# A change to a kernel

A Trainium2 kernel in raw Bass. Each change is traced through the code before it is run; then its result is given, and at the end why.

## The inputs

From the reference program:

~~~python
D_MODEL = 1024
BATCH = 1
SEQ = 512
DEPTH = 2
DEC_BATCH = 1
DEC_SEQ = 512
PAST_LEN = 128
N_META = 16
N_MIXERS = 2
N_ATTN_LAYERS = (DEPTH + 1) // 2
N_SSD_LAYERS = DEPTH // 2
EPS = 1e-6
MLA_HEADS = 16
QK_NOPE_DIM = 64
QK_ROPE_DIM = 32
QK_HEAD_DIM = QK_NOPE_DIM + QK_ROPE_DIM
V_HEAD_DIM = 64
Q_LORA_RANK = 384
KV_LORA_RANK = 256
ROPE_BASE = 10000.0
Q_BLOCK = 128
D_INNER = 2 * D_MODEL
SSD_HEAD_DIM = 64
SSD_HEADS = D_INNER // SSD_HEAD_DIM
SSD_GROUPS = 4
HEADS_PER_GROUP = SSD_HEADS // SSD_GROUPS
D_STATE = 128
D_CONV = 5
CONV_DIM = D_INNER + 2 * SSD_GROUPS * D_STATE
CHUNK = 128
META_PAD = CHUNK - N_META
FFN_HIDDEN = -(-8 * D_MODEL // (3 * 256)) * 256
kernel_name = 'hybrid_mla_ssd_encoder'
~~~

The reference program's inputs, by name, type and shape:

~~~text
x_prompt: float32 [1, 512, 1024]
x_sample: float32 [1, 512, 1024]
meta_tokens: float32 [16, 1024]
mix_norm: float32 [2, 1024]
ffn_norm: float32 [2, 1024]
mla_w_in: float32 [1, 1024, 672]
mla_q_norm: float32 [1, 384]
mla_kv_norm: float32 [1, 256]
mla_w_q_up: float32 [1, 384, 1536]
mla_w_kv_up: float32 [1, 256, 2048]
mla_q_head_norm: float32 [1, 96]
mla_k_head_norm: float32 [1, 96]
mla_w_out: float32 [1, 1024, 1024]
ssd_w_in: float32 [1, 1024, 5184]
ssd_conv_w: float32 [1, 5, 3072]
ssd_conv_b: float32 [1, 3072]
ssd_dt_bias: float32 [1, 2, 32]
ssd_a_log: float32 [1, 2, 32]
ssd_d: float32 [1, 32]
ssd_norm: float32 [1, 2048]
ssd_w_out: float32 [1, 2048, 1024]
ffn_w_gate: float32 [2, 1024, 2816]
ffn_w_up: float32 [2, 1024, 2816]
ffn_w_down: float32 [2, 2816, 1024]
final_norm: float32 [1024]
~~~

## The kernel

This version passes the check below. Parts that the changes do not touch are left out, as marked.

~~~python
import math
from contextlib import ExitStack, contextmanager
import numpy as np
import concourse.bass as bass
from concourse import mybir
F32 = mybir.dt.float32
F32R = mybir.dt.float32r
I32 = mybir.dt.int32
ALU = mybir.AluOpType
ACT = mybir.ActivationFunctionType
AX_X = mybir.AxisListType.X
AX_XY = mybir.AxisListType.XY
P = 128
D_MODEL = 1024
N_META = 16
SEQ = 512
NSEQ = 2
L = N_META + SEQ
T = NSEQ * L
# ... lines 20 to 22 left out
NB = 3
NT = T // NB
CB = NC // NB
KD = D_MODEL // P
EPS = 1e-6
HEADS, NOPE, ROPE, VD = 16, 64, 32, 64
QK = NOPE + ROPE
PAIRS = HEADS // 2
Q_RANK, KV_RANK = 384, 256
KQ, KKV = Q_RANK // P, KV_RANK // P
D_INNER, GROUPS, D_STATE, D_CONV, SHEADS, SP_ = 2048, 4, 128, 5, 32, 64
CONV_TILES = (D_INNER + 2 * GROUPS * D_STATE) // P
Z_TILES = D_INNER // P
TILES_PER_GROUP = Z_TILES // GROUPS
# ... lines 37 to 45 left out
WINS = WIN + NSEQ
HALF = 4
# ... lines 48 to 52 left out
CW = 106
KB = 5
KW = NSEQ * KB
QHALF = L // 2
# ... lines 57 to 63 stand in the diff
U_OUT = KD
U_FFN = F_TILES * 3
U_DT = 1
# ... lines 67 to 76 left out
def unit_qk(p):
    return U0_PAIR + 3 * (p // 2) + 2 * (p % 2)
def unit_v(g):
    return U0_PAIR + 3 * g + 1
# ... lines 81 to 90 left out
NCOLS = _n
C_IDENT, C_PAIR, C_UPPER, C_LOWER, C_ONES, C_STRICT_LOWER, C_STRICT_UPPER, C_MASK = (P * k for k in range(8))
B_FFN1, B_LAST = 1, 1
# ... lines 94 to 100 stand in the diff
        self.seen, self.made, self.running = {}, {}, []
    def _value(self, which, sem):
        n = (self.seen, self.made)[which].get(sem.name, 0)
# ... lines 104 to 107 left out
    def want(self, sem, k=1):
        self.seen[sem.name] = self.seen.get(sem.name, 0) + k
        return self._value(0, sem)
    def ahead(self, sem, k=1):
        return self._value(0, sem) + k
    def adds(self, sem, k=1):
        self.made[sem.name] = self.made.get(sem.name, 0) + k
        return k
# ... lines 116 to 133 left out
def banks(ap):
    return ap.rearrange("p (b n) -> p b n", b=NB)
def seqs(ap):
    return ap.rearrange("p (s n) -> p s n", s=NSEQ)
# ... lines 138 to 163 stand in the diff
    return w // CPS * L + N_META + w % CPS * CK if w < WIN else (w - WIN) * L
def real(ap):
    return seqs(ap)[:, :, N_META:]
def encoder(nc, tensors):
    base = ExitStack()
    def sem(name):
        return base.enter_context(nc.semaphore(name))
    def sb(name, shape, dt=F32, stack=None):
        return (stack or base).enter_context(nc.sbuf_tensor(name, shape, dt))
# ... lines 173 to 179 left out
    Whi = [sb(f"Whi{s}", [P, BLK, P], F32R) for s in range(2)]
    Wlo = [sb(f"Wlo{s}", [P, BLK, P], F32R) for s in range(2)]
    H = sb("H", [P, KD, T])
# ... lines 183 to 189 stand in the diff
    RT = sb("RT", [P, 3, WINS])
    KS = sb("KS", [CW, 2, KW])
    SMAX = sb("SMAX", [CW, NSEQ, KB])
    ident = const[:, C_IDENT:C_IDENT + P]
    ident_ch = const[0:CH, C_IDENT:C_IDENT + CH]
    pair_sum = const[:, C_PAIR:C_PAIR + P]
    upper = const[:, C_UPPER:C_UPPER + P]
    lower = const[:, C_LOWER:C_LOWER + P]
    strict_lower = const[:, C_STRICT_LOWER:C_STRICT_LOWER + P]
    is_meta = upper[:, N_META - 1:N_META]
    one = const[:, C_ONES:C_ONES + 1]
# ... lines 201 to 203 left out
    def col(name, k=0, n=1):
        return cols[:, COLS[name] + k:COLS[name] + k + n]
    def stat(k):
        return STAT[:, k, :]
    def tok(k, n=1):
        return TOK[:, k, :] if n == 1 else TOK[:, k:k + n, :]
    low = ExitStack()
    Uhi, Ulo = sb("Uhi", [P, KD, T], F32R, low), sb("Ulo", [P, KD, T], F32R, low)
    with ExitStack() as s:
        Chi, Clo = sb("Chi", [P, KQ + KKV, T], F32R, s), sb("Clo", [P, KQ + KKV, T], F32R, s)
        KR = [sb(f"KR{h}", [P, T], F32, s) for h in range(2)]
        with ExitStack() as s2:
            SSQ = [sb(f"SSQ{k}", [P, T], F32, s2) for k in range(2)]
            CF = [sb(f"CF{k}", [P, T], F32, s2) for k in range(2)]
        with ExitStack() as s2:
# ... lines 219 to 225 stand in the diff
        Ohi, Olo = sb("Ohi", [P, KD, T], F32R, s), sb("Olo", [P, KD, T], F32R, s)
    with ExitStack() as s:
        GATE, SILU, HID = (sb(n, [P, T], F32, s) for n in ("GATE", "SILU", "HID"))
        HIDhi, HIDlo = sb("HIDhi", [P, F_STEP, T], F32R, s), sb("HIDlo", [P, F_STEP, T], F32R, s)
# ... lines 230 to 259 left out
    with ExitStack() as s:
        STF, STB = sb("STF", [P, CPS, GC], F32, s), sb("STB", [P, CPS - 1, GC], F32, s)
# ... lines 262 to 269 left out
    LHS = [LHS0, LHS1]
    TA, TB = ([t[:, k * GC:(k + 1) * GC] for k in range(2)] for t in (SQ, SS))
    KX = RMS[:, 0:GC]
# ... lines 273 to 278 stand in the diff
        return PS[at:at + parts, NB * b:NB * b + NB, 0:n]
    def by_head(ap):
        return ap.rearrange("p (h n) -> p h n", h=HPG)
# ... lines 282 to 295 left out
    w_full = [sem(f"w_full{s}") for s in range(2)]
# ... lines 297 to 300 left out
    vec_steps, act_steps, pool_steps = sem("vec_steps"), sem("act_steps"), sem("pool_steps")
# ... lines 302 to 304 left out
    hi_ready, u_ready = sem("hi_ready"), sem("u_ready")
    sq_full, sq_free, sum_ready = sem("sq_full"), sem("sq_free"), sem("sum_ready")
    stat_full, row_ready = sem("stat_full"), sem("row_ready")
    scan_free = sem("scan_free")
# ... lines 309 to 318 stand in the diff
    out_ready, out_done = sem("out_ready"), sem("out_done")
    yc_ready, ys_ready, xt_full, xt_taken = (sem(n) for n in ("yc_ready", "ys_ready", "xt_full", "xt_taken"))
    xt_out, bc_out = ([sem(f"{n}{k}") for k in range(2)] for n in ("xt_out", "bc_out"))
# ... lines 322 to 338 left out
    def _(sp):
# ... lines 340 to 344 left out
        def load_z(group, q):
            u, v = V_Z + group * TILES_PER_GROUP, V_Z + group * TILES_PER_GROUP + q
            sp.wait_ge(w_full[v % 2], c.want(w_full[v % 2]))
# ... lines 348 to 351 left out
        def load_out(n):
            v, u = V_OUT + n, U0_SSD_OUT + n // (NSEQ * CPS) * CPS + n % CPS // 2
            sp.wait_ge(w_full[v % 2], c.want(w_full[v % 2]))
            at = n % 2 * HALF * P
# ... lines 356 to 358 left out
        def load_groups(i):
            g, s, k = i // NSEQ, i % NSEQ, i % 2
            cs, at = slice(s * CPS, (s + 1) * CPS), s * L + N_META
# ... lines 362 to 445 left out
        with sp.Fori(0, U_FFN // 2) as i, \
# ... lines 447 to 449 left out
            for k in range(2):
                s = (V_FFN1 + k) % 2
                sp.wait_ge(w_full[s], c.want(w_full[s]))
                load(i * 2 + (U0_FFN1 + k), s)
    @block.gpsimd
    def _(pool):
        c = Counts()
        def split(s, loads=1):
            pool.wait_ge(raw_full[s], c.want(raw_full[s], 16 * loads))
            pool.wait_ge(w_free[s], c.want(w_free[s]))
            pool.tensor_tensor(Whi[s][:], Wraw[s][:], ones.unsqueeze(1).broadcast_to([P, BLK, P]), ALU.mult)\
                .then_inc(pool_steps, c.adds(pool_steps))
            pool.wait_ge(pool_steps, c.given(pool_steps))
            pool.tensor_tensor(Wlo[s][:], Wraw[s][:], Whi[s][:].bitcast(F32), ALU.subtract)\
                .then_inc(w_full[s], c.adds(w_full[s]))
        def split_units(u0, n):
            per = {pool_steps: 2, w_full[0]: 1, w_full[1]: 1}
            with pool.Fori(0, n // 2) as i, \
# ... lines 468 to 470 left out
                for k in range(2):
                    split((u0 + k) % 2)
            if n % 2:
# ... lines 474 to 484 stand in the diff
                                   ones.unsqueeze(1).broadcast_to([P, 2 * KKV, P]), ALU.mult)\
                    .then_inc(pool_steps, c.adds(pool_steps))
# ... lines 487 to 497 stand in the diff
        def low_part(n):
            s = (V_OUT + n) % 2
            pool.wait_ge(raw_full[s], c.want(raw_full[s], 16))
            pool.wait_ge(whi_ready, n + 1)
            pool.tensor_tensor(Wlo[s][:], Wraw[s][:], Whi[s][:].bitcast(F32), ALU.subtract)\
                .then_inc(w_full[s], c.adds(w_full[s]))
# ... lines 504 to 527 left out
        def other_terms(n):
            i, k = divmod(n, CPS)
            if k < CPS - 1:
                pool.wait_ge(o_taken, READS * i + 2 * k + 2)
                pool.tensor_tensor(TA[n % 2], TA[n % 2], TB[n % 2], ALU.add).then_inc(pool_steps, c.adds(pool_steps))
# ... lines 533 to 560 left out
    def _(pe):
        c = Counts()
        now = {"slot": None, "release": None}
        def mm(out, lhsT, rhs, start=True, stop=True):
            ins = pe.matmul(out, lhsT, rhs, start=start, stop=stop, skip_group_check=True)
            if now["release"] is not None:
                ins.then_inc(w_free[now["release"]], c.adds(w_free[now["release"]]))
                now["release"] = None
            return ins
# ... lines 570 to 583 left out
        def real_product(out, blocks, Xhi, Xlo, kts, at, ready=None):
# ... lines 585 to 636 left out
        def wait_prep(*use):
            if PREP[use]:
                pe.wait_ge(prep_taken, PREP[use])
# ... lines 640 to 642 left out
        prepared = PS[:, A_PREP:A_PREP + NB, 0:NT]
        pieces = [(w, lo, min(hi, key_start(w) + CW)) for w in range(KW)
# ... lines 645 to 657 stand in the diff
                now["release"] = now["slot"]
        def project_v(g, part):
            s = unit_v(g) % 2
            if part == 0:
                pe.wait_ge(w_full[s], c.want(w_full[s]))
            wait_prep("v", g, part)
            for w in range(6 * part, (6, KW)[part]):
                i = w - 6 * part
                for kt in range(KKV):
                    for p, (Xs, W) in enumerate(((Chi, Whi), (Chi, Wlo), (Clo, Whi))):
                        ins = mm(PS[0:CW, A_PREP + i // 2, i % 2 * 2 * P:(i % 2 + 1) * 2 * P],
                                 Xs[:, KQ + kt, key_start(w):key_start(w) + CW], W[s][:, kt:2 * KKV:KKV, :],
                                 start=(kt == 0 and p == 0), stop=(kt == KKV - 1 and p == 2))
            ins.then_inc(prep_full, 1)
# ... lines 672 to 678 stand in the diff
            pe.wait_ge(q_squared, x + 1)
            wait_stats("q", x)
            sums_by_part(A_STAT, 0, SQ, mask((M_QE, M_QO)[x % 2])).then_inc(stats_full, 1)
        def spread(factor):
# ... lines 683 to 685 left out
            ins.then_inc(prep_full, 1)
        def spread_keys(x):
            pe.wait_ge(ks_ready, x // 2 + 1)
            wait_prep("ks", x)
            spread(KS[:, x % 2, :])
        def spread_queries(x):
            pe.wait_ge(qs_ready, x + 1)
            wait_prep("qs", x)
            spread(TOK[:, K_QS, :])
        def block_scores(x, s, b):
# ... lines 696 to 705 stand in the diff
            pe.wait_ge(prep_taken, PREP["max", x, s, KB - 1] + 1)
            wait_stats("max", x, s)
            pe.transpose(PS[0:KB, A_STAT, 0:CW], SMAX[:, s, :], ident[0:CW, 0:CW]).then_inc(stats_full, 1)
        def scores(t):
            m, b = divmod(t, KB)
# ... lines 711 to 713 left out
            if t % PER_HEAD == 0:
                pe.wait_ge(k_lo, x + 1)
                pe.wait_ge(q_lo, x + 1)
            if b == 0 and h == 0:
                pe.wait_ge(stats_taken, STATS["max", x, s] + 1)
            at = key_start(KB * s + b)
            of = slice(s * L + h * QHALF, s * L + (h + 1) * QHALF)
# ... lines 721 to 723 left out
            mm(out, KLO[x % 2][:, at:at + CW], QHI[x % 2][:, of], start=False, stop=False)
            mm(out, MINUS[:], SHIFT[:, m // 2 % SHIFTS, h * QHALF:(h + 1) * QHALF], start=False).then_inc(sc_full, 1)
        def outputs(t):
            m, b = divmod(t, KB)
            x, s = m // 4, m // 2 % 2
# ... lines 729 to 736 stand in the diff
                      PT[:, t % PROBS, :], start=(b == 0), stop=(b == KB - 1), skip_group_check=True).then_inc(pv_done, 1)
# ... lines 738 to 747 stand in the diff
        for j in range(-1, HEADS):
            nxt, after = j + 1, j + 2
            for i in range(PER_HEAD):
                t = j * PER_HEAD + i
# ... lines 752 to 782 stand in the diff
            outputs(t)
        now["slot"] = None
# ... lines 785 to 789 left out
        def feed_forward(u0, b0, meta):
# ... lines 791 to 818 left out
            sums_by_token(0, SS, one).then_inc(stat_full, c.adds(stat_full))
# ... lines 820 to 890 left out
        def cumulative_sums():
# ... lines 892 to 895 left out
            at = (WINS + NSEQ) * SHEADS
# ... lines 897 to 1072 left out
    def _(act):
# ... lines 1074 to 1086 left out
        def take_rms(b):
# ... lines 1088 to 1090 left out
            act.sem_inc(grp_free[b], 1)
            act.sem_inc(rms_ready, 1)
        act.dma_start(cols[:], cols_d).then_inc(const_in, 16)
        act.dma_start(const[:], const_d).then_inc(const_in, 16)
        for k in range(KD):
            act.dma_start(H[:, k, :], x_d[k]).then_inc(x_in[k], 16)
        act.dma_start(trig_k, trig_d[2]).then_inc(trig_in, 16)
        for s in (*w_free, *grp_free):
            act.sem_inc(s, 1)
        act.wait_ge(const_in, c.want(const_in, 16 * 2))
        gain_and_squares("mix0", lambda k: act.wait_ge(x_in[k], c.want(x_in[k], 16)))
        for m in range(KQ + KKV):
# ... lines 1103 to 1106 left out
            act.activation(banks(CF[b][:]), group(b), ACT.Copy).then_inc(act_steps, c.adds(act_steps))
            act.wait_ge(act_steps, c.given(act_steps))
            act.sem_inc(grp_free[b], 1)
            gain = col("q_norm", m) if m < KQ else col("kv_norm", m - KQ)
            act.activation(Chi[:, m, :], CF[b][:], ACT.Copy, scale=gain).then_inc(hi_ready, c.adds(hi_ready))
# ... lines 1112 to 1114 left out
        act.activation(banks(CF[1][:]), group(1), ACT.Copy).then_inc(act_steps, c.adds(act_steps))
        act.wait_ge(act_steps, c.given(act_steps))
        act.sem_inc(grp_free[1], 1)
        act.wait_ge(sum_ready, c.want(sum_ready))
        act.activation(SQ[:], CF[1][:], ACT.Square).then_inc(rope_sq, c.adds(rope_sq))
        act.wait_ge(to_scalar[0], c.want(to_scalar[0]))
        act.activation(banks(KR[0][NOPE:P, :]), group(0, parts=P - NOPE, at=NOPE), ACT.Copy)\
            .then_inc(act_steps, c.adds(act_steps))
# ... lines 1123 to 1126 left out
        for k in range(2):
            act.dma_start(trig_q[:, k, :], trig_d[k]).then_inc(trig_in, 16)
        act.activation(SHIFT[:].rearrange("p s l -> p (s l)"), one.broadcast_to([P, SHIFTS * L]), ACT.Copy, scale=0.0)\
# ... lines 1130 to 1146 stand in the diff
                act.wait_ge(q_hi, x)
                act.wait_ge(q_lo, x)
            act.activation(banks(QR[:]), prepared, ACT.Copy).then_inc(prep_taken, 1)
            act.wait_ge(prep_taken, PREP["q", x] + 1)
            if x:
                act.wait_ge(stats_full, STATS["q", x - 1] + 1)
            act.activation(SQ[:], QR[:], ACT.Square).then_inc(q_squared, 1)
        def high_k(x):
            act.wait_ge(prep_taken, PREP["ks", x] + 1)
            if x >= 2:
                act.wait_ge(sc_full, (x - 1) * PER_HEAD)
            act.activation(KHI[x % 2][:], SS[:], ACT.Copy).then_inc(k_hi, 1)
        def high_q(x):
            act.wait_ge(prep_taken, PREP["qs", x] + 1)
            act.activation(QHI[x % 2][:], QR[:], ACT.Copy).then_inc(q_hi, 1)
        def exponentials_of(t):
            act.wait_ge(sc_full, t + 1)
# ... lines 1164 to 1170 stand in the diff
            for i in range(PER_HEAD):
# ... lines 1172 to 1188 stand in the diff
        for k in range(KD):
            act.dma_start(H[:, k, :], x_d[k]).then_inc(x_in[k], 16)
        gain_and_squares("ffn0", lambda k: act.wait_ge(h_ready, c.want(h_ready)))
        def feed_forward(b, n):
# ... lines 1193 to 1196 left out
            def split(k):
                act.wait_ge(hid_ready, c.want(hid_ready))
                act.activation(HIDhi[:, k, 0:n], HID[:, 0:n], ACT.Copy).then_inc(hid_hi, c.adds(hid_hi))
# ... lines 1200 to 1213 left out
        act.wait_ge(hi_ready, c.given(hi_ready))
        for k in range(KD):
            act.dma_start(saved_d[k], H[:, k, :]).then_inc(h_saved, 16)
        act.wait_ge(to_scalar[1], c.want(to_scalar[1]))
        act.activation(banks(XC[0:2 * SHEADS, :]), group(1, parts=2 * SHEADS), ACT.Copy)\
            .then_inc(act_steps, c.adds(act_steps))
        act.wait_ge(act_steps, c.given(act_steps))
        act.sem_inc(grp_free[1], 1)
        act.sem_inc(dt_raw, 1)
        act.wait_ge(to_scalar[0], c.want(to_scalar[0]))
        act.activation(real(RMS[:]), real_group(0), ACT.Copy).then_inc(act_steps, c.adds(act_steps))
        act.activation(seqs(RMS[:])[:, :, 0:N_META],
                       PS[:, NSEQ, 0:NSEQ * N_META].rearrange("p (s n) -> p s n", s=NSEQ), ACT.Copy)\
            .then_inc(act_steps, c.adds(act_steps))
# ... lines 1228 to 1318 left out
        def high_rows(r, j):
# ... lines 1320 to 1322 left out
            act.activation(YThi[:, j, :], PS[:, (4, 6, 7, 4)[j], :], ACT.Copy,
                           scale=col("ssd_norm", r // NSEQ * TILES_PER_GROUP + j)).then_inc(t_hi, 1)
# ... lines 1325 to 1367 left out
    def _(vec):
# ... lines 1369 to 1404 left out
        def part_sum(bank, k, n=1):
            ap = PS[0:CW, bank, k * KW:(k + n) * KW]
            return ap if n == 1 else ap.rearrange("p (k w) -> p k w", w=KW)
        def step(ins):
            ins.then_inc(vec_steps, c.adds(vec_steps))
            vec.wait_ge(vec_steps, c.given(vec_steps))
        def rms_factor(width):
# ... lines 1412 to 1416 left out
            vec.sem_inc(row_ready, 1)
# ... lines 1418 to 1420 left out
        for m in range(KQ + KKV):
            vec.wait_ge(hi_ready, c.want(hi_ready))
            gain = col("q_norm", m) if m < KQ else col("kv_norm", m - KQ)
            vec.scalar_tensor_tensor(Clo[:, m, :], CF[m % 2][:], gain, Chi[:, m, :].bitcast(F32),
                                     ALU.mult, ALU.subtract).then_inc(u_ready, c.adds(u_ready))
# ... lines 1426 to 1445 left out
        step(vec.scalar_tensor_tensor(tok(K_RR), part_sum(STAT_BANK, 3), 1.0 / QK, tok(K_R1SQ), ALU.mult, ALU.mult))
        vec.sem_inc(row_ready, 1)
        step(vec.tensor_scalar(tok(K_RR), tok(K_RR), EPS, None, ALU.add))
        step(vec.tensor_copy(tok(K_BV), tok(K_B)))
        for w in range(KB - 1, KW, KB):
# ... lines 1451 to 1472 stand in the diff
                ins = vec.tensor_tensor(V[g % 2][:, w0:w1, :, h * P:h * P + VD], of[:, :, :, h, :],
                                        TOK[:, K_BV, w0:w1].unsqueeze(2).unsqueeze(3).broadcast_to([CW, w1 - w0, 2, VD]),
                                        ALU.mult)
                if h:
                    ins.then_inc(prep_taken, 1)
                else:
                    ins.then_inc(vec_steps, c.adds(vec_steps))
        def key_factors(p):
            vec.wait_ge(stats_full, STATS["k", p] + 1)
            vec.tensor_tensor(tok(K_V, 2), part_sum(A_STAT, 0, 2), pairwise(K_B2), ALU.mult).then_inc(stats_taken, 1)
            vec.wait_ge(stats_taken, STATS["k", p] + 1)
            step(vec.tensor_tensor(tok(K_V, 2), tok(K_V, 2), pairwise(K_RR), ALU.add))
            rsqrt(tok(K_KF, 2), tok(K_V, 2), tok(K_TMP, 2))
# ... lines 1486 to 1491 stand in the diff
            vec.wait_ge(stats_taken, STATS["q", x] + 1)
            step(vec.tensor_scalar(tok(K_V), tok(K_V), EPS, None, ALU.add))
            if x:
                vec.wait_ge(prep_full, PREP["qs", x - 1] + 1)
            rsqrt(tok(K_QS), tok(K_V), tok(K_TMP))
            step(vec.scalar_tensor_tensor(tok(K_QS), tok(K_QS), 1.0 / math.sqrt(QK), tok(K_A), ALU.mult, ALU.mult))
            vec.sem_inc(qs_ready, 1)
        def scale_keys(x):
            vec.wait_ge(prep_full, PREP["ks", x] + 1)
            if x:
                vec.wait_ge(k_hi, x)
                vec.wait_ge(k_lo, x)
            vec.wait_ge(stats_full, STATS["k", x // 2] + 1)
            vec.tensor_tensor(banks(SS[:]), banks(KR[x % 2][:]), prepared, ALU.mult).then_inc(prep_taken, 1)
        def scale_queries(x):
            vec.wait_ge(prep_full, PREP["qs", x] + 1)
            vec.wait_ge(q_turned, x + 1)
            vec.tensor_tensor(banks(QR[:]), banks(QR[:]), prepared, ALU.mult).then_inc(prep_taken, 1)
        def low_k(x):
            vec.wait_ge(k_hi, x + 1)
            vec.tensor_tensor(KLO[x % 2][:], SS[:], KHI[x % 2][:].bitcast(F32), ALU.subtract).then_inc(k_lo, 1)
        def low_q(x):
            vec.wait_ge(q_hi, x + 1)
            vec.tensor_tensor(QLO[x % 2][:], QR[:], QHI[x % 2][:].bitcast(F32), ALU.subtract).then_inc(q_lo, 1)
        def block_maximum(x, s, b):
# ... lines 1517 to 1523 stand in the diff
            vec.wait_ge(stats_full, STATS["max", x, s] + 1)
            if n >= SHIFTS:
                vec.wait_ge(sc_full, 2 * KB * (n - SHIFTS + 1))
            whole = (KB - 1) * CW
            vec.tensor_tensor(SHIFT[0:KB, n % SHIFTS, 0:whole].rearrange("p (b q) -> p b q", q=CW),
                              PS[0:KB, A_STAT, 0:CW].unsqueeze(1).broadcast_to([KB, KB - 1, CW]),
                              ident[0:KB, 0:KB - 1].unsqueeze(2).broadcast_to([KB, KB - 1, CW]), ALU.mult)\
                .then_inc(vec_steps, c.adds(vec_steps))
            vec.tensor_tensor(SHIFT[0:KB, n % SHIFTS, whole:L], PS[0:KB, A_STAT, CW - (L - whole):CW],
                              ident[0:KB, KB - 1:KB].broadcast_to([KB, L - whole]), ALU.mult).then_inc(stats_taken, 1)
        def take_attended(m):
            x, s, h = m // 4, m // 2 % 2, m % 2
            even = x % 2 == 0
# ... lines 1537 to 1587 stand in the diff
            if final:
                ins.then_inc(vec_steps, c.adds(vec_steps))
                vec.wait_ge(vec_steps, c.given(vec_steps))
                vec.sem_inc(grp_free[b], 1)
                vec.sem_inc(h_ready, 1)
# ... lines 1593 to 1598 left out
        def feed_forward(b0, after, meta):
            b = [b0]
            n = T if meta else NSEQ * SEQ
            of = group if meta else real_group
# ... lines 1603 to 1608 left out
            def add_down(m, g, final):
# ... lines 1610 to 1612 left out
                if final:
                    ins.then_inc(vec_steps, c.adds(vec_steps))
                    vec.wait_ge(vec_steps, c.given(vec_steps))
                    vec.sem_inc(grp_free[g], 1)
                    vec.sem_inc(h_ready, 1)
                else:
                    ins.then_inc(grp_free[g], c.adds(grp_free[g]))
            def gate(g):
# ... lines 1621 to 1624 left out
                vec.sem_inc(grp_free[g], 1)
                vec.sem_inc(gate_ready, 1)
# ... lines 1627 to 1672 left out
        for at, n, bank in ((0, WIN, NB * b), (WIN, NSEQ, NB * b + 1)):
# ... lines 1674 to 1679 left out
        def conv(t, g):
# ... lines 1681 to 1691 left out
            for tap in (0, 1, 3, 4):
                off = tap - mid
                to = slice(max(0, -off), L - max(0, off))
                of = slice(max(0, off), L - max(0, -off))
# ... lines 1696 to 1732 left out
        at = WINS * SHEADS
# ... lines 1734 to 1784 left out
        def take_state(i, q):
            J = JOBS * i + q
            vec.wait_ge(s_full, J + 1)
            bank = PS[:, 4 if q % 2 or q == 0 else 5, :]
# ... lines 1789 to 1793 left out
            to = STF[:, (q + 1) // 2, :] if q % 2 else behind(i, 3 - q // 2)
# ... lines 1795 to 1929 left out
def head_order(h, v):
    nope, rope = v[..., :NOPE], v[..., NOPE:]
# ... lines 1932 to 1948 left out
def weight_stream(a):
    w_in = a["mla_w_in"][0]
    rope = w_in[:, Q_RANK + KV_RANK:]
    rope = np.concatenate([rope, swapped(rope)] * 2, 1)
# ... lines 1953 to 2037 left out
~~~

## The check

Each version is built for the chip and then run in the instruction-level simulator with its race detector on. The run must end, and the outputs must be finite and agree with the reference within bounds. A version can fail by a data race, a semaphore race, a deadlock, NaN or inf, wrong values, a read of memory that it has not written, or a refusal by the build. The simulator fills memory that was never written with NaN and refuses most reads of bytes that still belong to an earlier tile.

## Change 1, to the kernel above

~~~diff
--- before.py
+++ after.py
@@ -57,7 +57,8 @@
 PER_HEAD = NSEQ * 2 * KB
 A_SCORE, A_OUT, A_PREP, A_STAT = 0, 2, 4, 7
 PROBS = 4
-SHIFTS = 3
+SHIFTS = 2
+SUMMED = PAIRS - 1
 HG_LOADS = 8
 U_MLA_IN = KQ + KKV + 1
 U_PAIR = 2
@@ -94,7 +95,8 @@
 M_QE, M_QO, M_KE, M_KO, M_ROPE = range(5)
 NCONST = C_MASK + 5
 S_R1, S_V, S_TMP = 0, 1, 2
-K_R1, K_R1SQ, K_A, K_B, K_A2, K_B2, K_RR, K_V, K_TMP, K_QS, K_KF, K_BV, K_RB = 0, 1, 2, 3, 4, 5, 6, 7, 9, 11, 12, 14, 15
+K_R1, K_R1SQ, K_A, K_B, K_A2, K_B2, K_RR, K_V, K_TMP, K_QS, K_KF, K_BV, K_RB, K_ONE = \
+    0, 1, 2, 3, 4, 5, 6, 7, 9, 11, 12, 14, 15, 16
 INPUTS = ("x", "w", "cols", "rows", "const", "trig")
 class Counts:
     def __init__(self):
@@ -138,26 +140,27 @@
 def key_start(w):
     return w // KB * L + min(w % KB * CW, L - CW)
 def prep_orders():
-    prep = [("k", 0), ("q", 0), ("v", 0, 0), ("v", 0, 1), ("rope",)]
-    stats = []
+    prep, stats = [("q", 0), ("rope",)], []
     for j in range(-1, HEADS):
         nxt, after = j + 1, j + 2
         if nxt < HEADS:
-            if nxt and nxt % 4 == 0:
-                prep.append(("v", nxt // 4, 1))
+            if nxt % 2 == 0:
+                prep.append(("k", nxt // 2))
+            stats.append(("q", nxt))
             if nxt % 2 == 0:
                 stats.append(("k", nxt // 2))
-            stats.append(("q", nxt))
-            prep += [("ks", nxt), ("qs", nxt)]
+            if nxt % 4 == 0:
+                prep.append(("v", nxt // 4, 0))
+            prep.append(("qs", nxt))
+            if nxt % 4 == 0:
+                prep.append(("v", nxt // 4, 1))
+            prep.append(("ks", nxt))
             for s in range(NSEQ):
                 prep += [("max", nxt, s, b) for b in range(KB)]
                 stats.append(("max", nxt, s))
         if after < HEADS:
-            if after % 2 == 0:
-                prep.append(("k", after // 2))
             prep.append(("q", after))
-            if after % 4 == 0:
-                prep.append(("v", after // 4, 0))
+    prep += [("sum", p) for p in range(SUMMED)]
     return {n: i for i, n in enumerate(prep)}, {n: i for i, n in enumerate(stats)}
 PREP, STATS = prep_orders()
 def window_start(w):
@@ -183,7 +186,7 @@
     cols = sb("cols", [P, NCOLS])
     const = sb("const", [P, NCONST])
     STAT = sb("STAT", [CH, 3, NC])
-    TOK = sb("TOK", [CW, 16, KW])
+    TOK = sb("TOK", [CW, 17, KW])
     SQ = sb("SQ", [P, T])
     SS = sb("SS", [P, T])
     RMS = sb("RMS", [P, T])
@@ -219,7 +222,7 @@
             QR = sb("QR", [P, T], F32, s2)
             PT = sb("PT", [CW, PROBS, QHALF], F32, s2)
             SHIFT = sb("SHIFT", [P, SHIFTS, L], F32R, s2)
-            MINUS = sb("MINUS", [P, CW], F32R, s2)
+            SUMS = sb("SUMS", [P, T], F32, s2)
     trig_k = RMS[:, 0:L]
     trig_q = RMS[:].rearrange("p (h l) -> p h l", h=2)
     with ExitStack() as s:
@@ -273,6 +276,7 @@
     with ExitStack() as s:
         QHI, QLO, KHI, KLO = ([sb(f"{n}{h}", [P, T], F32R, s) for h in range(2)] for n in ("QHI", "QLO", "KHI", "KLO"))
         V = [sb(f"V{k}", [CW, KW, 2, 3 * VD], F32, s) for k in range(2)]
+        MINUS = sb("MINUS", [P, CW], F32R, s)
     PS = base.enter_context(nc.psum_tensor("PS", [P, 8, 512], F32))
     STAT_BANK = 6
     def group(b, n=NT, parts=P, at=0):
@@ -309,10 +313,12 @@
     rms_ready = sem("rms_ready")
     trig_in, rope_sq, rope_ready = sem("trig_in"), sem("rope_sq"), sem("rope_ready")
     prep_full, prep_taken, stats_full, stats_taken = (sem(n) for n in ("prep_full", "prep_taken", "stats_full", "stats_taken"))
-    q_squared, q_turned, ks_ready, qs_ready = (sem(n) for n in ("q_squared", "q_turned", "ks_ready", "qs_ready"))
-    k_hi, k_lo, q_hi, q_lo, v_ones = (sem(n) for n in ("k_hi", "k_lo", "q_hi", "q_lo", "v_ones"))
+    q_squared, k_squared, q_turned = sem("q_squared"), sem("k_squared"), sem("q_turned")
+    ks_ready, qs_ready = sem("ks_ready"), sem("qs_ready")
+    k_hi, k_lo, q_hi, q_lo = (sem(n) for n in ("k_hi", "k_lo", "q_hi", "q_lo"))
+    sel_ready, recip, summed, summed_rows = (sem(n) for n in ("sel_ready", "recip", "summed", "summed_rows"))
     sc_full, p_ready, pv_done, att_taken = (sem(n) for n in ("sc_full", "p_ready", "pv_done", "att_taken"))
-    minus_ready, recip, trig_scaled = sem("minus_ready"), sem("recip"), sem("trig_scaled")
+    minus_ready = sem("minus_ready")
     o_split, h_loaded = sem("o_split"), sem("h_loaded")
     gate_ready, silu_ready, hid_ready = sem("gate_ready"), sem("silu_ready"), sem("hid_ready")
     hid_hi, hid_split = sem("hid_hi"), sem("hid_split")
@@ -474,11 +480,10 @@
                 split((u0 + n - 1) % 2)
         pool.wait_ge(const_in, c.want(const_in, 16 * 2))
         split_units(0, U0_PAIR)
-        for x in range(HEADS):
-            if x % 2 == 0:
-                split(unit_qk(x // 2) % 2)
-            if x % 4 == 0:
-                s = unit_v(x // 4) % 2
+        for p in range(PAIRS):
+            split(unit_qk(p) % 2)
+            if p % 2 == 0:
+                s = unit_v(p // 2) % 2
                 pool.wait_ge(raw_full[s], c.want(raw_full[s], 32))
                 pool.wait_ge(w_free[s], c.want(w_free[s]))
                 pool.tensor_tensor(Whi[s][:, 0:2 * KKV], Wraw[s][:, 0:2 * KKV],
@@ -487,11 +492,6 @@
                 pool.wait_ge(pool_steps, c.given(pool_steps))
                 pool.tensor_tensor(Wlo[s][:, 0:2 * KKV], Wraw[s][:, 0:2 * KKV], Whi[s][:, 0:2 * KKV].bitcast(F32),
                                    ALU.subtract).then_inc(w_full[s], c.adds(w_full[s]))
-            pool.wait_ge(q_squared, x + 1)
-            if x == 0:
-                pool.wait_ge(trig_scaled, 2)
-            pool.tensor_tensor(seqs(QR[:]), seqs(QR[:]), trig_q[:, x % 2, :].unsqueeze(1).broadcast_to([P, NSEQ, L]),
-                               ALU.mult).then_inc(q_turned, 1)
         split_units(U0_OUT, V_Z - U0_OUT)
         for v in range(V_Z, V_OUT):
             split(v % 2, 2)
@@ -645,13 +645,14 @@
                   for lo, hi in ((max(key_start(w), n * NT), (n + 1) * NT) for n in range(NB))
                   if max(lo, key_start(w)) < min(hi, key_start(w) + CW)]
         def project_k(p):
-            s = unit_qk(p) % 2
-            pe.wait_ge(w_full[s], c.want(w_full[s]))
-            now["slot"] = s
+            now["slot"] = unit_qk(p) % 2
             wait_prep("k", p)
             product(prepared, range(2 * KQ, 2 * KQ + KKV), Chi, Clo, range(KQ, KQ + KKV)).then_inc(prep_full, 1)
         def project_q(x):
-            now["slot"] = unit_qk(x // 2) % 2
+            s = unit_qk(x // 2) % 2
+            if x % 2 == 0:
+                pe.wait_ge(w_full[s], c.want(w_full[s]))
+            now["slot"] = s
             wait_prep("q", x)
             product(prepared, range(x % 2 * KQ, x % 2 * KQ + KQ), Chi, Clo, range(KQ)).then_inc(prep_full, 1)
             if x % 2:
@@ -672,7 +673,7 @@
             if part:
                 now["release"] = s
         def key_norms(p):
-            pe.wait_ge(prep_taken, PREP["k", p] + 1)
+            pe.wait_ge(k_squared, p + 1)
             wait_stats("k", p)
             sums_by_part(A_STAT, 0, SS, mask(M_KE, 2)).then_inc(stats_full, 1)
         def query_norms(x):
@@ -696,10 +697,15 @@
             if s == 0 and b == 0:
                 pe.wait_ge(k_hi, x + 1)
                 pe.wait_ge(q_hi, x + 1)
-            wait_prep("max", x, s, b)
+            bank = A_PREP
+            if x:
+                wait_prep("max", x, s, b)
+            else:
+                bank = A_SCORE + 2 * ((s + b) % 2)
+                pe.wait_ge(prep_taken, PREP["max", x, s, b] - 1)
             at = key_start(KB * s + b)
             for h in range(2):
-                ins = mm(PS[0:CW, A_PREP + h, 0:QHALF], QHI[x % 2][:, at:at + CW],
+                ins = mm(PS[0:CW, bank + h, 0:QHALF], QHI[x % 2][:, at:at + CW],
                          KHI[x % 2][:, s * L + h * QHALF:s * L + (h + 1) * QHALF])
             ins.then_inc(prep_full, 1)
         def turn_maxima(x, s):
@@ -729,8 +735,6 @@
             pe.wait_ge(p_ready, t + 1)
             if b == 0 and m >= 2:
                 pe.wait_ge(att_taken, m - 1)
-            if t == 0:
-                pe.wait_ge(v_ones, 1)
             if t % (4 * PER_HEAD) == 0:
                 pe.wait_ge(prep_taken, PREP["v", x // 4, 1] + 1)
             pe.matmul(PS[:, A_OUT + m % 2, 0:QHALF], V[x // 4 % 2][:, KB * s + b, x // 2 % 2, x % 2 * VD:x % 2 * VD + P],
@@ -738,10 +742,15 @@
         now["release"], now["slot"] = now["slot"], None
         for g in range(2):
             pe.wait_ge(grp_free[g], c.ahead(grp_free[g]))
-        project_k(0)
+        def spread_sums(p):
+            if p == 0:
+                pe.wait_ge(sel_ready, 2)
+                pe.wait_ge(summed, 4)
+            wait_prep("sum", p)
+            for n in range(NB):
+                ins = mm(prepared[:, n, :], QR[:, p * P:(p + 1) * P], SUMS[:, n * NT:(n + 1) * NT])
+            ins.then_inc(prep_full, 1)
         project_q(0)
-        project_v(0, 0)
-        project_v(0, 1)
         wait_prep("rope")
         spread(TOK[:, K_RB, :])
         pe.wait_ge(minus_ready, 2)
@@ -752,31 +761,33 @@
                 if j >= 0:
                     scores(t)
                 if nxt < HEADS:
-                    if i == 0 and nxt and nxt % 4 == 0:
-                        project_v(nxt // 4, 1)
                     if i == 0 and nxt % 2 == 0:
-                        key_norms(nxt // 2)
+                        project_k(nxt // 2)
                     if i == 1:
                         query_norms(nxt)
-                    if i == 2:
-                        spread_keys(nxt)
+                    if i == 2 and nxt % 2 == 0:
+                        key_norms(nxt // 2)
+                    if i == 3 and nxt % 4 == 0:
+                        project_v(nxt // 4, 0)
                     if i == 4:
                         spread_queries(nxt)
-                    if 8 <= i < 8 + KB:
-                        block_scores(nxt, 0, i - 8)
-                    if i == 8 + KB:
+                    if i == 5 and nxt % 4 == 0:
+                        project_v(nxt // 4, 1)
+                    if i == 6:
+                        spread_keys(nxt)
+                    if 9 <= i < 9 + KB:
+                        block_scores(nxt, 0, i - 9)
+                    if 9 + KB <= i < 9 + 2 * KB:
+                        block_scores(nxt, 1, i - 9 - KB)
+                    if i == 15:
                         turn_maxima(nxt, 0)
-                    if 8 + KB <= i < 8 + 2 * KB:
-                        block_scores(nxt, 1, i - 8 - KB)
-                    if i == 8 + 2 * KB:
+                if i == 19:
+                    if after < HEADS:
+                        project_q(after)
+                    if nxt < HEADS:
                         turn_maxima(nxt, 1)
-                if after < HEADS:
-                    if i == 18 and after % 2 == 0:
-                        project_k(after // 2)
-                    if i == 19:
-                        project_q(after)
-                        if after % 4 == 0:
-                            project_v(after // 4, 0)
+                if j == HEADS - 1 and 8 <= i < 8 + SUMMED:
+                    spread_sums(i - 8)
                 if t >= 2:
                     outputs(t - 2)
         for t in range(HEADS * PER_HEAD - 2, HEADS * PER_HEAD):
@@ -1130,17 +1141,21 @@
             .then_inc(minus_ready, 1)
         act.activation(MINUS[:], upper[:, KB - 1:KB].broadcast_to([P, CW]), ACT.Copy, scale=-1.0).then_inc(minus_ready, 1)
         prepared = PS[:, A_PREP:A_PREP + NB, 0:NT]
-        def take_k(p):
+        def square_k(p):
             act.wait_ge(prep_full, PREP["k", p] + 1)
             if p:
-                act.wait_ge(prep_taken, PREP["ks", 2 * p - 1] + 1)
                 act.wait_ge(k_lo, 2 * p)
                 act.wait_ge(k_hi, 2 * p)
-            act.activation(banks(KR[0][0:NOPE, :]), prepared[0:NOPE], ACT.Copy, scale=col("k_nope")[0:NOPE])\
-                .then_inc(act_steps, c.adds(act_steps))
-            act.activation(banks(KR[1][NOPE:P, :]), prepared[NOPE:P], ACT.Copy, scale=col("k_nope")[NOPE:P])\
-                .then_inc(act_steps, c.adds(act_steps))
-            act.activation(banks(SS[:]), prepared, ACT.Square).then_inc(prep_taken, 1)
+            act.activation(banks(SS[:]), prepared, ACT.Square).then_inc(k_squared, 1)
+        def take_k(p, h):
+            of = slice(h * NOPE, (h + 1) * NOPE)
+            if p and h == 0:
+                act.wait_ge(prep_taken, PREP["ks", 2 * p - 1] + 1)
+            ins = act.activation(banks(KR[h][of, :]), prepared[of], ACT.Copy, scale=col("k_nope")[of])
+            if h:
+                ins.then_inc(prep_taken, 1)
+            else:
+                ins.then_inc(act_steps, c.adds(act_steps))
         def take_q(x):
             act.wait_ge(prep_full, PREP["q", x] + 1)
             if x:
@@ -1164,7 +1179,14 @@
             if t >= PROBS:
                 act.wait_ge(pv_done, t - PROBS + 1)
             act.activation(PT[:, t % PROBS, :], PS[0:CW, A_SCORE + t % 2, 0:QHALF], ACT.Exp).then_inc(p_ready, 1)
-        take_k(0)
+        def selections():
+            act.wait_ge(q_hi, HEADS)
+            act.wait_ge(q_lo, HEADS)
+            for h in range(2):
+                of = QR[:, 0:SUMMED * P].rearrange("p (m h n) -> p m h n", h=2, n=VD)[:, :, h, :]
+                at = (1 - h) * VD
+                act.activation(of, ident[:, at:at + SUMMED].unsqueeze(2).broadcast_to([P, SUMMED, VD]), ACT.Copy)\
+                    .then_inc(sel_ready, 1)
         take_q(0)
         for j in range(-1, HEADS):
             nxt, after = j + 1, j + 2
@@ -1172,17 +1194,26 @@
                 if j >= 0:
                     exponentials_of(j * PER_HEAD + i)
                 if nxt < HEADS:
-                    if i == 5:
-                        high_k(nxt)
+                    if nxt % 2 == 0:
+                        if i == 0:
+                            square_k(nxt // 2)
+                        if 0 < i < 3:
+                            take_k(nxt // 2, i - 1)
                     if i == 6:
                         high_q(nxt)
-                if after < HEADS:
-                    if i == 18 and after % 2 == 0:
-                        take_k(after // 2)
-                    if i == 19:
-                        take_q(after)
+                    if i == 7:
+                        high_k(nxt)
+                if i == 19 and after < HEADS:
+                    take_q(after)
+                if j == HEADS - 1:
+                    if i == 0:
+                        selections()
+                    if 10 <= i < 10 + SUMMED:
+                        k = i - 10
+                        act.wait_ge(prep_taken, PREP["sum", k] + 1)
+                        act.activation(Ohi[:, k, :], H[:, k, :], ACT.Copy).then_inc(hi_ready, c.adds(hi_ready))
         act.wait_ge(att_taken, 4 * HEADS)
-        for k in range(KD):
+        for k in range(SUMMED, KD):
             act.activation(Ohi[:, k, :], H[:, k, :], ACT.Copy).then_inc(hi_ready, c.adds(hi_ready))
         act.wait_ge(o_split, c.want(o_split, KD))
         act.wait_ge(hi_ready, c.given(hi_ready))
@@ -1451,22 +1482,36 @@
             step(vec.tensor_tensor(TOK[:, K_BV, w:w + 1], TOK[:, K_B, w:w + 1], lower[0:CW, 2:3], ALU.mult))
         vec.wait_ge(trig_in, c.want(trig_in, 32))
         for h in range(2):
-            vec.tensor_scalar(trig_q[:, h, :], trig_q[:, h, :], col("q_head", h), None, ALU.mult)\
-                .then_inc(trig_scaled, 1)
+            step(vec.tensor_scalar(trig_q[:, h, :], trig_q[:, h, :], col("q_head", h), None, ALU.mult))
         prepared = PS[:, A_PREP:A_PREP + NB, 0:NT]
         def pairwise(k):
             return tok(k).unsqueeze(1).broadcast_to([CW, 2, KW])
-        def ones_beside_v():
+        def sum_tables():
+            step(vec.tensor_copy(tok(K_ONE), one[0:CW].broadcast_to([CW, KW])))
+            for w in range(KB - 1, KW, KB):
+                step(vec.tensor_copy(TOK[:, K_ONE, w:w + 1], lower[0:CW, 2:3]))
             for k in range(2):
-                step(vec.tensor_copy(V[k][:, :, :, VD:2 * VD], one[0:CW].unsqueeze(1).unsqueeze(1).broadcast_to([CW, KW, 2, VD])))
-                for w in range(KB - 1, KW, KB):
-                    step(vec.tensor_copy(V[k][:, w, :, VD:2 * VD], lower[0:CW, 2:3].unsqueeze(1).broadcast_to([CW, 2, VD])))
-            vec.sem_inc(v_ones, 1)
+                step(vec.tensor_copy(V[k][:, :, :, VD:2 * VD],
+                                     const[0:CW, C_STRICT_UPPER:C_STRICT_UPPER + 1].unsqueeze(1).unsqueeze(1).broadcast_to([CW, KW, 2, VD])))
+            step(vec.tensor_tensor(RT[:, 0, 0:1], lower[:, SUMMED:SUMMED + 1], lower[:, VD:VD + 1], ALU.subtract))
+            step(vec.tensor_tensor(RT[:, 0, 0:1], RT[:, 0, 0:1], lower[:, VD + SUMMED:VD + SUMMED + 1], ALU.add))
+            step(vec.tensor_copy(SUMS[:], RT[:, 0, 0:1].broadcast_to([P, T])))
+        def mark_sums(g):
+            for e in range(2):
+                p = 2 * g + e
+                if g >= 2:
+                    step(vec.tensor_copy(V[g % 2][:, :, e, VD + p - 4:VD + p - 3],
+                                         const[0:CW, C_STRICT_UPPER:C_STRICT_UPPER + 1].unsqueeze(1).broadcast_to([CW, KW, 1])))
+                n = 1 if p < SUMMED else VD
+                at = VD + p if p < SUMMED else VD
+                step(vec.tensor_copy(V[g % 2][:, :, e, at:at + n], tok(K_ONE).unsqueeze(2).broadcast_to([CW, KW, n])))
         def take_v(g, part):
             w0, w1 = 6 * part, (6, KW)[part]
             vec.wait_ge(prep_full, PREP["v", g, part] + 1)
             if g >= 2:
                 vec.wait_ge(pv_done, (4 * g - 4) * PER_HEAD)
+            if part == 0:
+                mark_sums(g)
             of = PS[0:CW, A_PREP:A_PREP + NB, :].rearrange("p b n -> p (b n)")[:, 0:(w1 - w0) * 2 * P]\
                 .rearrange("p (w e h n) -> p w e h n", e=2, h=2, n=VD)
             for h in range(2):
@@ -1486,6 +1531,10 @@
             if p:
                 vec.wait_ge(prep_full, PREP["ks", 2 * p - 1] + 1)
             vec.tensor_tensor(KS[:], tok(K_KF, 2), pairwise(K_B), ALU.mult).then_inc(ks_ready, 1)
+        def turn_queries(x):
+            vec.wait_ge(q_squared, x + 1)
+            vec.tensor_tensor(seqs(QR[:]), seqs(QR[:]), trig_q[:, x % 2, :].unsqueeze(1).broadcast_to([P, NSEQ, L]),
+                              ALU.mult).then_inc(q_turned, 1)
         def query_factors(x):
             vec.wait_ge(stats_full, STATS["q", x] + 1)
             vec.tensor_tensor(tok(K_V), part_sum(A_STAT, 0), tok(K_A2), ALU.mult).then_inc(stats_taken, 1)
@@ -1517,7 +1566,8 @@
             vec.wait_ge(prep_full, PREP["max", x, s, b] + 1)
             if x:
                 vec.wait_ge(stats_full, STATS["max", x - 1, s] + 1)
-            vec.tensor_reduce(SMAX[:, s, b:b + 1], PS[0:CW, A_PREP:A_PREP + 2, 0:QHALF], AX_XY, ALU.max)\
+            bank = A_PREP if x else A_SCORE + 2 * ((s + b) % 2)
+            vec.tensor_reduce(SMAX[:, s, b:b + 1], PS[0:CW, bank:bank + 2, 0:QHALF], AX_XY, ALU.max)\
                 .then_inc(prep_taken, 1)
         def shift_rows(x, s):
             n = 2 * x + s
@@ -1537,51 +1587,88 @@
             of, total = (slice(0, VD), slice(VD, P)) if even else (slice(VD, P), slice(0, VD))
             vec.wait_ge(pv_done, KB * (m + 1))
             bank = A_OUT + m % 2
-            to = H[of, x // 2, s * L + h * QHALF:s * L + (h + 1) * QHALF]
-            vec.reciprocal(to, PS[total, bank, 0:QHALF]).then_inc(recip, 1)
-            vec.wait_ge(recip, m + 1)
-            vec.tensor_tensor(to, to, PS[of, bank, 0:QHALF], ALU.mult).then_inc(att_taken, 1)
-        take_v(0, 0)
-        take_v(0, 1)
+            at = slice(s * L + h * QHALF, s * L + (h + 1) * QHALF)
+            to = H[of, x // 2, at]
+            if x // 2 < SUMMED:
+                if m >= 8:
+                    vec.wait_ge(summed_rows, m - 7)
+                vec.tensor_tensor(SUMS[total, at], SUMS[total, at], PS[total, bank, 0:QHALF], ALU.add)\
+                    .then_inc(summed_rows, 1)
+                vec.tensor_copy(to, PS[of, bank, 0:QHALF]).then_inc(att_taken, 1)
+            else:
+                vec.reciprocal(to, PS[total, bank, 0:QHALF]).then_inc(recip, 1)
+                vec.wait_ge(recip, m - 4 * 2 * SUMMED + 1)
+                vec.tensor_tensor(to, to, PS[of, bank, 0:QHALF], ALU.mult).then_inc(att_taken, 1)
+        def invert_sums(k):
+            vec.wait_ge(summed_rows, 4 * 2 * SUMMED)
+            at = slice(k * QHALF, (k + 1) * QHALF)
+            vec.reciprocal(SUMS[:, at], SUMS[:, at]).then_inc(summed, 1)
+        def normalise(p):
+            vec.wait_ge(prep_full, PREP["sum", p] + 1)
+            vec.wait_ge(att_taken, 4 * 2 * SUMMED)
+            vec.tensor_tensor(banks(H[:, p, :]), banks(H[:, p, :]), prepared, ALU.mult).then_inc(prep_taken, 1)
+        def low_out(k):
+            vec.wait_ge(hi_ready, c.want(hi_ready))
+            vec.tensor_tensor(Olo[:, k, :], H[:, k, :], Ohi[:, k, :].bitcast(F32), ALU.subtract)\
+                .then_inc(o_split, c.adds(o_split))
         vec.wait_ge(prep_full, PREP["rope",] + 1)
         step(vec.tensor_tensor(banks(KR[0][NOPE:P, :]), banks(KR[0][NOPE:P, :]), prepared[NOPE:P], ALU.mult))
         vec.tensor_tensor(banks(KR[1][0:NOPE, :]), banks(KR[1][0:NOPE, :]), prepared[0:NOPE], ALU.mult)\
             .then_inc(prep_taken, 1)
         vec.wait_ge(minus_ready, 2)
+        turn_queries(0)
+        sum_tables()
         for j in range(-1, HEADS):
             nxt = j + 1
-            if nxt < HEADS:
-                if nxt and nxt % 4 == 0:
-                    take_v(nxt // 4, 1)
-                if nxt % 2 == 0:
-                    key_factors(nxt // 2)
-                query_factors(nxt)
+            if j >= 0:
+                shift_rows(j, 1)
+            if j >= 0 and nxt < HEADS:
+                turn_queries(nxt)
             if j >= 1:
                 take_attended(4 * j - 1)
             if nxt < HEADS:
-                scale_keys(nxt)
+                query_factors(nxt)
+                if nxt % 2 == 0:
+                    key_factors(nxt // 2)
+                if nxt % 4 == 0:
+                    take_v(nxt // 4, 0)
                 scale_queries(nxt)
-                low_k(nxt)
-                low_q(nxt)
-            if j < 0:
-                ones_beside_v()
+                if nxt % 4 == 0:
+                    take_v(nxt // 4, 1)
+            if j == HEADS - 1:
+                for k in (2, 3):
+                    invert_sums(k)
             if j >= 0:
                 take_attended(4 * j)
-            for s in range(NSEQ):
+            if nxt < HEADS:
+                scale_keys(nxt)
+                low_q(nxt)
+                low_k(nxt)
                 for b in range(KB):
-                    if nxt < HEADS:
-                        block_maximum(nxt, s, b)
-                    if b == KB - 2 and j >= 0:
-                        take_attended(4 * j + 1 + s)
-                if nxt < HEADS:
-                    shift_rows(nxt, s)
-            if j + 2 < HEADS and (j + 2) % 4 == 0:
-                take_v((j + 2) // 4, 0)
+                    block_maximum(nxt, 0, b)
+                    if b == 2 and j >= 0:
+                        take_attended(4 * j + 1)
+                for b in range(KB):
+                    block_maximum(nxt, 1, b)
+                    if b == 1:
+                        shift_rows(nxt, 0)
+                    if b == 2 and j >= 0:
+                        take_attended(4 * j + 2)
+                if j == HEADS - 2:
+                    for k in range(2):
+                        invert_sums(k)
+            else:
+                for p in range(SUMMED):
+                    normalise(p)
+                    if p == 2:
+                        take_attended(4 * j + 1)
+                    if p == 4:
+                        take_attended(4 * j + 2)
+                for k in range(4):
+                    low_out(k)
         take_attended(4 * HEADS - 1)
-        for k in range(KD):
-            vec.wait_ge(hi_ready, c.want(hi_ready))
-            vec.tensor_tensor(Olo[:, k, :], H[:, k, :], Ohi[:, k, :].bitcast(F32), ALU.subtract)\
-                .then_inc(o_split, c.adds(o_split))
+        for k in range(4, KD):
+            low_out(k)
         def add_to_h(m, b, final):
             vec.wait_ge(to_vector[b], c.want(to_vector[b]))
             ins = vec.tensor_tensor(banks(H[:, m, :]), banks(H[:, m, :]), group(b), ALU.add)
~~~

### Trace

1. Hunks in order.
- SHIFTS 3→2; SUMMED = 7; new TOK slot K_ONE = 16 and TOK grows to 17 slots.
- `prep_orders` is reordered, and seven `("sum", p)` entries follow at the end.
- MINUS moves from `s2` to the stack of QHI and V; SUMS [128,1056] takes its place.
- Semaphores k_squared, sel_ready, summed and summed_rows are new; v_ones and trig_scaled go.
- Pool loses the multiply of QR by trig_q; Vector gets `turn_queries`.
- PE: the w_full wait moves from `project_k` to `project_q`; `block_scores` uses banks 0-3 for x = 0; `spread_sums` is new; the loop slots change.
- ACT: `square_k`, a split `take_k`, `selections`, early Ohi writes.
- Vector: `sum_tables`, `mark_sums`, a new `take_attended`, `invert_sums`, `normalise`, `low_out`, and a new order.

2. Space and overlays. The old `s2` held 4224+4224+6336+424 = 15208 bytes; the new one holds 4·4224 = 16896, equal to SSQ plus CF. Chi, Clo and KR take 50688, so the stack ends at 67584, equal to Ohi plus Olo. If both stacks start at one base, Olo[4..7] lie over QR, PT, SHIFT and SUMS, and Olo[2..3] over KR. Only `low_out(0..3)` run early; `low_out(4..7)` follow `take_attended(63)`, which waits `pv_done` 320, after every read of PT and SHIFT. Closed. The moved MINUS (424 bytes after 64512 of QHI..V) fits in 67584 bytes if it lies over Uhi/Ulo; ACT writes it after `to_scalar[0]`. The lines fixing that base and the last Ulo read are left out.

3. Does the PE order match PREP? For j = -1 the order is q0, rope, k0 (i=0), v00 (3), qs0 (4), v01 (5), ks0 (6), ten maxima (9..18), q1 (19). PREP lists the same. STATS lists q, k, max0, max1; PE issues them at i = 1, 2, 15, 19. They match.

4. The rope spread now waits only for `prep_taken` 1, given by ACT. Is K_RB written by then? No printed line writes K_RB, and the body of `spread` and PE's `row_ready` waits are left out. This stays open.

5. Banks for x = 0: `bank = A_SCORE + 2 * ((s + b) % 2)` with a wait for `PREP - 1`. Block n reuses the bank pair of block n-2, whose take is included in that count: (0,3) uses banks 2-3, (0,4) banks 0-1, (1,0) banks 2-3. `project_q(1)` waits for all ten takes before head 0's scores and outputs come back to banks 0-3. Closed by `wait_prep("q", x)`.

6. SHIFTS = 2: `shift_rows` n waits `sc_full` 10·(n-1), which covers every score through m//2 = n-2, the slot's previous user. For `shift_rows(nxt, 0)` that is 20j+10 scores, which PE has issued by i = 9, before the turn at i = 15. `shift_rows(j, 1)` needs 20j scores, all issued by the end of head j-1. No cycle here.

7. SS and KR: `square_k` waits k_hi and k_lo 2p before rewriting SS; `scale_keys` waits `STATS["k"]+1`, after `key_norms` has read SS. `take_k(p, 0)` waits for ks of head 2p-1, the last KR reader. Closed.

8. Are the sums right? For pair p, `mark_sums` puts ones in column VD+p; even heads give row 64+p and odd heads row p. The SUMS start column is lower[:,7]-lower[:,64]+lower[:,71]: zero in rows 0-6 and 64-70, one elsewhere, so the reciprocal is finite. `selections` picks row 64+m for half 0 and row m for half 1, as needed. Column p-4 is cleared after `pv_done` (4g-4)·20, so V's old readers are done. `summed_rows` reaches 56 with m = 55, taken at j = 14, before `invert_sums(0)`. Rolling reuse every 8 m waits m-7. Values close.

9. Weight slots: q0, k0, q1 share one unit, with the wait in q0 and the release after q1; v0 sits in the other slot. The pool's order qk0, v0, qk1, qk2, v1 follows PE's first uses. Closed.

10. Last head, j = 15, t = 300+i. Can Vector and PE block each other around `spread_sums`? PE runs `spread_sums(i - 8)` at i = 8..14, before `outputs(t - 2)` in the same trip. `wait_prep("sum", p)` demands every earlier take, so `spread_sums(p)` needs `normalise(p-1)`. Each prep has exactly one `prep_taken` increment (in `take_k` and `take_v` only h = 1 gives it), so no spare increment can satisfy the wait.
- `take_attended(60)` needs `pv_done` 305: outputs(304) is issued at i = 6. Passes.
- `normalise(0..2)` follow `spread_sums(0..2)` at i = 8..10. Passes.
- `take_attended(61)` after `normalise(2)` needs 310: outputs(309) at i = 11, behind `spread_sums(3)`, which needs only `normalise(2)`. Passes.
- `normalise(3)` and `normalise(4)` follow `spread_sums(3)` and (4) at i = 11 and 12. PE issues `spread_sums(5)` at i = 13, then outputs(311).
- Vector, after `normalise(4)`, runs `if p == 4: take_attended(4 * j + 2)`, m = 62. It does `vec.wait_ge(pv_done, KB * (m + 1))` = 315, so outputs(314) must finish; PE issues that at i = 16.
- PE at i = 14 reaches `spread_sums(6)`, whose wait needs `normalise(5)`. On Vector's queue `normalise(5)` stands after `take_attended(62)`.

11. Can anything break that cycle? PE is stopped before outputs(312), so `pv_done` can reach only 312 (outputs 0..311), short of 315. The Trainium skill's page on PSUM calls the VectorE queue strict FIFO, and each engine has its own instruction stream, so neither `normalise(5)` nor outputs(312..314) can be reached past the blocked wait. ACT's `exponentials_of` increments only `p_ready`, and its Ohi copies only `hi_ready`. Nothing else increments `pv_done` or `prep_taken`. The cycle holds on every schedule.

12. `low_out(0..3)` wait for `hi_ready` given after `sum` takes 0..3, already made, so they add no second cycle, but they stand behind the blocked wait.

13. Weighing: the rope order in step 4 and the overlay in step 2 rest on omitted lines and are only possible faults. The cycle between `spread_sums(6)` on PE and `take_attended(62)` on Vector is certain from printed lines: PE holds for `normalise(5)`, Vector for `pv_done` 315. The forecast is a run that stops in the last head.

Verdict before the run: it deadlocks (chance of passing: 4 in 100).

### Result

The version deadlocked.

~~~text
DeadlockException: Deadlock detected!
simulate(): machine quiescent with 43 timeline(s) still parked — deadlock:
  core 0 I-15008: parked on SemWait { wait: SyncWait { sync_type: semaphore, id: 154, ant_name: Some("sc_full"), wait_mode: sem_ge_imm, wait_value: Some(316), wait_reg: None }, receive_overhead_ns: 4 }
  core 0 I-18350: parked on SemWait { wait: SyncWait { sync_type: semaphore, id: 156, ant_name: Some("pv_done"), wait_mode: sem_ge_imm, wait_value: Some(315), wait_reg: None }, receive_overhead_ns: 7 }
  core 0 I-20783: parked on SemWait { wait: SyncWait { sync_type: semaphore, id: 102, ant_name: Some("w_full0"), wait_mode: sem_ge_reg, wait_value: None, wait_reg: Some("SP_tmp_95") }, receive_overhead_ns: 0 }
  core 0 I-608: parked on SemWait { wait: SyncWait { sync_type: semaphore, id: 104, ant_name: Some("w_free0"), wait_mode: sem_ge_reg, wait_value: None, wait_reg: Some("Pool_tmp_605") }, receive_overhead_ns: 35 }
  core 0 I-6398: parked on SemWait { wait: SyncWait { sync_type: semaphore, id: 138, ant_name: Some("prep_taken"), wait_mode: sem_ge_imm, wait_value: Some(231), wait_reg: None }, receive_overhead_ns: 29 }
[cut]
~~~

## Trying a fix

Step 10 found it. I-18350, `pv_done` 315, is Vector in `take_attended(62)`; I-6398, `prep_taken` 231, is PE in `spread_sums(6)`, awaiting `normalise(5)`. `sc_full` 316 is ACT's `exponentials_of(315)`, stalled behind PE. The message is cut. The line at fault is `if p == 4:`.

~~~diff
--- before.py
+++ after.py
@@ -1663,5 +1663,5 @@
                     if p == 2:
                         take_attended(4 * j + 1)
-                    if p == 4:
+                    if p == SUMMED - 1:
                         take_attended(4 * j + 2)
                 for k in range(4):
~~~

`normalise(5)` then needs only `spread_sums(5)` at i = 13, so `spread_sums(6)` passes and outputs(314) follows at i = 16 for `take_attended(62)`. `take_attended(61)` needs outputs(309) at i = 11, already ahead of its dependents. No count or space changes; bank 2 is still read before `low_out(0)`. The remaining risk is the left-out output projection, which the hang hid and which must accept early `Ohi` and `Olo`. Chance of passing: 85 in 100.

The patched version passed the check.

The run confirms the cure; the patched version was not run on a chip. The change is kept. What is given up is the place of `take_attended(62)` between two `normalise` calls. A place right after `normalise(5)` would also have broken the cycle. The remark on the output projection rests on left-out lines; this pass shows no fault there. `take_attended(61)` under `if p == 2:` needs no mending.

## Why change 1 failed

An increment that one in-order queue awaits must not stand, on the other queue, behind a wait that only the first queue's later work can meet. The rule comes from the code's wait values and from each engine having its own instruction stream, as the Trainium skill's page Trainium Architecture — The Big Picture states. The page on PSUM adds that Vector's queue is strict FIFO and that matmuls run in program order. Before the change the last head had no preparation for PE to wait on, so `outputs` depended on no `prep_taken` from Vector there. A chip would hang there too (not run).

The trace in hindsight. The forecast was right, and steps 10 and 11 decided it. The awaited 231 recounts: `prep_orders` makes 225 entries before the sums (2 + 8 + 8 + 32 + 160 + 15), and `spread_sums(6)` adds 6. Step 10's other checks recount too: 305 is met at i = 6 and 310 at i = 11. Steps 2 and 4 rested in part on left-out lines (the stack base, the last Ulo read and the write of K_RB). The patched version keeps those lines unchanged and passed, so the simulator's check found no fault there; the chip is not settled by that.

To carry over. When new work is interleaved on two in-order queues, list for each trip what each queue has issued before its wait, and check that the awaited increment does not stand, on the other queue, behind a wait that only work after the first queue's own wait can meet. A wait that work already issued will meet is no fault, as `take_attended(61)` ahead of `normalise(3)` shows.
